# A change to a kernel

A Trainium2 kernel in Tile. Each change is traced through the code before it is run; then its result is given, and at the end why.

## The inputs

From the reference program:

~~~python
D_MODEL = 1024
BATCH = 1
SEQ = 256
DEPTH = 2
GRID_W = 64
CTX_LEN = 256
N_MIXERS = 2
N_HEADS = 16
N_KV_HEADS = 4
HEAD_DIM = D_MODEL // N_HEADS
GROUP = N_HEADS // N_KV_HEADS
Q_DIM = N_HEADS * HEAD_DIM
KV_DIM = N_KV_HEADS * HEAD_DIM
WINDOW = 128
BLOCK = 128
ROPE_THETA = 10000.0
ROPE_QUARTER = HEAD_DIM // 4
CONV_WIDTH = 3
D_FF = 2816
N_MOD = 9
RMS_EPS = 1e-6
NEG_INF = -1e30
HALF_STEP = 0.5
kernel_name = 'hybrid_shortconv_swa_macaron_dit'
_drawn_inputs = setup_inputs
def setup_inputs(seed: int = 0) -> dict:
    key = jax.random.key(seed)
    ks = jax.random.split(key, 16)
    n_conv = (DEPTH + 1) // N_MIXERS
    n_attn = DEPTH // N_MIXERS
    def w(k, shape, fan_in, gain=1.0):
        return gain * fan_in ** -0.5 * jax.random.normal(k, shape, jnp.float32)
    return {
        'x': jax.random.normal(ks[0], (BATCH, SEQ, D_MODEL), jnp.float32),
        'c': jax.random.normal(ks[1], (BATCH, D_MODEL), jnp.float32),
        'ctx': jax.random.normal(ks[2], (BATCH, CTX_LEN, D_MODEL), jnp.float32),
        'c_ctx': jax.random.normal(ks[3], (D_MODEL,), jnp.float32),
        'w_mod': w(ks[4], (DEPTH, D_MODEL, N_MOD * D_MODEL), D_MODEL, 0.5),
        'b_mod': 0.02 * jax.random.normal(ks[5], (DEPTH, N_MOD * D_MODEL), jnp.float32),
        'norm_g': 1.0 + 0.05 * jax.random.normal(ks[6], (DEPTH, 6, D_MODEL), jnp.float32),
        'ffn_w_gu': w(ks[7], (DEPTH, 2, D_MODEL, 2 * D_FF), D_MODEL),
        'ffn_w_down': w(ks[8], (DEPTH, 2, D_FF, D_MODEL), D_FF),
        'conv_w_in': w(ks[9], (n_conv, D_MODEL, 3 * D_MODEL), D_MODEL),
        'conv_w': w(ks[10], (n_conv, CONV_WIDTH, D_MODEL), CONV_WIDTH),
        'conv_w_out': w(ks[11], (n_conv, D_MODEL, D_MODEL), D_MODEL),
        'attn_w_qkv': w(ks[12], (n_attn, D_MODEL, Q_DIM + 2 * KV_DIM), D_MODEL),
        'attn_w_o': w(ks[13], (n_attn, Q_DIM, D_MODEL), Q_DIM),
        'attn_sink': 0.5 * jax.random.normal(ks[14], (n_attn, N_HEADS), jnp.float32),
    }
def setup_inputs(seed=0):
    import zlib
    import numpy as np
    out = dict(_drawn_inputs(seed))
    spreads = {}
    factors = {'attn_sink': 8.0}
    for name, (base, spread) in spreads.items():
        noise = np.random.default_rng([zlib.crc32(name.encode()), seed]).standard_normal(out[name].shape)
        drawn = base * np.exp(spread * noise) if base else spread * noise
        out[name] = __import__('jax').numpy.asarray(drawn.astype(out[name].dtype))
    for name, factor in factors.items():
        out[name] = (out[name] * factor).astype(out[name].dtype)
    return out
~~~

## The kernel

This version passes the check below. Parts that the changes do not touch are left out, as marked.

~~~python
from contextlib import ExitStack
import numpy as np
import concourse.bass as bass
import concourse.bacc as bacc
import concourse.tile as tile
from concourse import mybir
from concourse.bass_utils import run_bass_kernel_spmd
from concourse.masks import make_identity
F32 = mybir.dt.float32
F32R = mybir.dt.float32r
BF16 = mybir.dt.bfloat16
AF = mybir.ActivationFunctionType
ALU = mybir.AluOpType
AX = mybir.AxisListType
P = 128
D = 1024
KT = D // P
S = 256
N = 2 * S
DFF = 2816
FT = DFF // P
CHUNKS = {0: ((0, 7), (7, 14), (14, 22)), 2: ((0, 7), (7, 14), (14, 22)), 3: ((0, 7), (7, 14), (14, 22))}
HQ, HKV, HD = 16, 4, 64
GRID_W = 64
EPS = 1e-6
SLOT = 8
RING = 8
DOTS = [0, 3, 4, 5]
PAIRS = [1, 2, 6, 7]
ORDER = "ddwxzwdwdwswdwwsddwdss"
START = "c0 d000 d010 c1 d001 r0 d011 s0 r1 p0 s1 r2 p1 n04 d301 n06 n10 r3 n02 n00 n14 r4 d310 h0 t0 d400 r5 . d401 h1 d311 n12 d300 d411 h2 d410 . h3 r6 d500 r7 d510 h4 . t1 d501 d511 . n16 h5 h6 . h7 . . ."
RAW = 3
TAIL = [[[(0, 1), (2, 3), (4, 5), (6, 7)], [(0,), (1,), (2,), (3,), (4,), (5,), (6,), (7,)]], [[(0, 1), (2,), (3,), (4,), (5,), (6,), (7,)], [(0,), (1,), (2,), (3,), (4,), (5,), (6,), (7,)]], [[(0, 1), (2, 3), (4,), (5,), (6,), (7,)], [(0, 1), (2, 3), (4,), (5,), (6,), (7,)]], [[(0, 1), (2, 3), (4,), (5,), (6,), (7,)], [(0,), (1,), (2,), (3,), (4,), (5,), (6,), (7,)]]]
HEADS = [[[], []], [[(0, 1), (2,), (3,)], [(0,), (1,), (2,), (3,)]], [[(0, 1), (2,), (3,)], [(0,), (1,), (2,), (3,)]], [[], []]]
CONV_HEAD = 2
AT_TAIL = [(2.34, 3.97, 15.14, 16.36), (2.26, 3.97, 15.49, 17.43), (2.59, 3.6, 14.42, 17.25), (2.03, 2.96, 12.85, 16.35)]
AT_HEAD = [(2.1, 4.38, 12.64, 12.75), (3.64, 4.86, 13.86, 15.27), (3.45, 5.01, 14.82, 16.43), (1.54, 2.67, 12.39, 14.05)]
NMODS = (7, 6, 15)
PACE = 1
QUERIES = [(0, 1), (2, 3), (4,), (5,)]
LATE = 16
TURN = 3
SPARE = (0, 1, 0, 1, 0)
ATT = "s0 q6 s0 q7 x0 p s1 p s1 t00 x1 s2 r0 t01 t02 r1 s2 t03 v00 s3 v01 t10 t11 v02 s3 t12 v03 t13 v10 v11 t20 v12 s4 t21 v20 s4 v13 t22 t23 s5 t30 v21 s5 t31 v22 v30 v23 t32 t33 s6 t40 v31 s6 t41 v40 v32 o000 o001 t42 v41 v33 t43 o002 s7 t50 t51 o003 v50 v42 v43 s7 t52 t60 o010 v51 t53 t61 v52 v60 o011 t62 v53 t70 v61 t71 v62 t72 v70 t63 o012 v71 v63 t73 o013 v72 v73 o100 o101 o102 o103"
EXPT = 1
SCALE = "VAAG"
POOL = {0, 256, 2, 3, 1, 259, 260, 263, 264, 147, 148, 155, 156, 163, 165, 169, 170, 173, 176, 177, 178, 179, 54, 56, 58, 60, 61, 64, 68, 71, 72, 78, 91, 92, 94, 95, 223, 97, 99, 230, 103, 104, 233, 106, 235, 108, 236, 240, 114, 243, 245, 246, 247, 248, 249, 255}
X = slice(0, S)
Z = slice(S, N)
ALL = slice(0, N)
MODS = [(0, 1, 1), (0, 0, 1), (0, 2, 1), (0, 4, 1), (0, 3, 1), (0, 5, 1), (0, 7, 1), (0, 6, 1), (0, 8, 1),
        (1, 1, 1), (1, 0, 1), (1, 2, 1), (1, 4, 1), (1, 3, 1), (1, 5, 0), (1, 7, 0), (1, 6, 0), (1, 8, 0)]
def q_perm():
    heads = []
    for t in range(8):
        p, j = divmod(t, 4)
        heads += [8 * p + j, 8 * p + 4 + j]
    return np.concatenate([np.arange(h * HD, (h + 1) * HD) for h in heads])
def tiles_of(w):
    k, m = w.shape
    return w.reshape(k // P, P, m // P, P).transpose(2, 0, 1, 3)
def slots_of(seq):
    n = seq.shape[0]
    return seq.reshape(n // SLOT, SLOT, P, P).transpose(0, 2, 1, 3).reshape(n // SLOT, P, SLOT * P)
def halves_of(w):
    k = w.shape[0] // P
    return w.reshape(k // 2, 2, P, 2, 512).transpose(3, 0, 2, 1, 4).reshape(k, P, D)
def ffn_slots(w_gu, w_down, chunks):
    gu = tiles_of(w_gu)
    dn = tiles_of(w_down)
    out = []
    for a, b in chunks:
        out.append(slots_of(np.stack([gu[a:b], gu[FT + a:FT + b]], 1).reshape(-1, P, P)))
        out.append(slots_of(dn[:, a:b].reshape(-1, P, P)))
    return out
def lay_out(i):
    f = np.float32
    w = []
    w += ffn_slots(i["ffn_w_gu"][0, 0], i["ffn_w_down"][0, 0], CHUNKS[0])
    w[0][:4] = slots_of(w[0][:4].reshape(4, P, KT, P).transpose(2, 0, 1, 3).reshape(-1, P, P))
    ci = tiles_of(i["conv_w_in"][0]).reshape(3, 8, KT, P, P)
    w.append(slots_of(ci[[1, 2, 0]].transpose(1, 0, 2, 3, 4).reshape(-1, P, P)))
    w.append(slots_of(tiles_of(i["conv_w_out"][0]).reshape(-1, P, P)))
    w += ffn_slots(i["ffn_w_gu"][0, 1], i["ffn_w_down"][0, 1], CHUNKS[2])
    w += ffn_slots(i["ffn_w_gu"][1, 0], i["ffn_w_down"][1, 0], CHUNKS[3])
    qkv = i["attn_w_qkv"][0]
    pm = q_perm()
    q = slots_of(tiles_of(qkv[:, pm]).reshape(-1, P, P))
    v = qkv[:, D + 256:].reshape(2, 4, P, 256).transpose(0, 2, 1, 3).reshape(2, P, 1024)
    w += [q[:6], slots_of(tiles_of(qkv[:, D:D + 256]).reshape(-1, P, P)), v, q[6:]]
    w.append(halves_of(i["attn_w_o"][0][pm]))
    gu = tiles_of(i["ffn_w_gu"][1, 1]).reshape(2, FT, KT, P, P)
    w.append(slots_of(gu.transpose(1, 0, 2, 3, 4).reshape(-1, P, P)))
    w.append(halves_of(i["ffn_w_down"][1, 1]))
    wst = np.concatenate(w, 0)
    wm = i["w_mod"].reshape(2, D, 9, D).transpose(0, 2, 3, 1)
    wm = np.stack([wm[l, c] for l, c, _ in MODS]).reshape(len(MODS), KT, P, D)
    front = wm[:2].copy()
    wm[0] = front[:, DOTS].transpose(1, 0, 2, 3).reshape(KT, P, D)
    wide = front[:, PAIRS].reshape(2, 2, 2, P, KT, P).transpose(1, 4, 5, 0, 2, 3).reshape(2, 4, 2, P, 512)
    wm[1] = wide.transpose(0, 1, 3, 2, 4).reshape(KT, P, D)
    bm = i["b_mod"].reshape(2, 9, KT, P)
    bm = np.stack([bm[l, c] for l, c, _ in MODS]).transpose(2, 0, 1)
    ng = i["norm_g"].reshape(12, KT, P).transpose(2, 0, 1)
    cw = i["conv_w"][0].reshape(3, KT, P).transpose(2, 0, 1)
    xz = np.concatenate([i["x"][0], i["ctx"][0]], 0).reshape(N, KT, P).transpose(2, 1, 0)
    d = np.arange(HD)
    axis, half, quar = d // 32, (d // 16) % 2, d % 16
    tok = np.arange(S)
    inv = f(10000.0) ** (-(np.arange(16, dtype=f)) / f(16))
    pos = np.stack([(tok // GRID_W).astype(f), (tok % GRID_W).astype(f)])
    ang = pos[axis] * inv[quar][:, None]
    cos = np.tile(np.cos(ang), (2, 1)).astype(f)
    sin = np.tile(np.sin(ang), (2, 1)).astype(f)
    rot = np.zeros((P, P), f)
    for o in range(P):
        if half[o % HD] == 0:
            rot[o + 16, o] = -1.0
        else:
            rot[o - 16, o] = 1.0
    a = np.arange(P)
    m0 = np.where(a[None, :] <= a[:, None], 0.0, -1e30).astype(f)
    m1 = np.where(a[:, None] <= a[None, :], 0.0, -1e30).astype(f)
    cst = np.concatenate([cos, sin, cos * f(HD ** -0.5), sin * f(HD ** -0.5), rot, m0, m1], 1)
    cc = np.stack([i["c"].reshape(D), i["c_ctx"].reshape(D)])
    cp = cc.reshape(2, KT, P).transpose(2, 1, 0)
    vec = np.concatenate([cp.reshape(P, -1), bm.reshape(P, -1), ng.reshape(P, -1), cw.reshape(P, -1)], 1)
    arrays = dict(xz=xz, wst=wst, wmd=wm.reshape(-1, P, D), vec=vec, cst=cst, cc=cc.reshape(1, 2 * D),
                  snk=i["attn_sink"].reshape(1, HQ))
    return {k: np.ascontiguousarray(a) for k, a in arrays.items()}
CUTS = [(0, slice(0, 512)), (1, slice(0, 512)), (1, slice(0, S)), (1, slice(S, 512))]
class Kernel:
    def __init__(self, ctx, tc, a):
# ... lines 134 to 136 left out
        self.cp = ent(tc.tile_pool(name="cp", bufs=1))
        self.ring = ent(tc.tile_pool(name="ring", bufs=RING))
        self.wk = ent(tc.tile_pool(name="wk", bufs=2))
        self.ps = ent(tc.tile_pool(name="ps", bufs=4, space=bass.MemoryType.PSUM))
        self.st = ent(tc.tile_pool(name="st", bufs=2, space=bass.MemoryType.PSUM))
        self.ut = ent(tc.tile_pool(name="ut", bufs=2, space=bass.MemoryType.PSUM))
        self.slot_at = 0
        self.slots = {}
# ... lines 145 to 149 left out
        cp = self.cp
        crow = []
        for v in range(2):
            t = self.ring.tile([1, D], F32, name="crow", tag="raw", bufs=RAW)
# ... lines 154 to 156 left out
        self.vec = cp.tile([P, nvec], F32, name="vec")
# ... lines 158 to 163 left out
        self.xra = cp.tile([P, KT, N], F32, name="xr")
        self.xr = [self.xra[:, k] for k in range(KT)]
        self.one = cp.tile([P, 1], F32, name="one")
        nc.gpsimd.memset(self.one, 1.0)
        self.mean = cp.tile([P, 1], F32, name="mean")
        nc.gpsimd.memset(self.mean, 1.0 / D)
        self.mhalf = cp.tile([P, 2], F32, name="mhalf")
        nc.gpsimd.memset(self.mhalf, -0.5)
        self.ident = cp.tile([P, P], F32, name="ident")
        make_identity(nc, self.ident)
        self.sp = cp.tile([P, KT, 2], F32, name="sp")
        nc.scalar.activation(self.sp.rearrange("p k v -> p (k v)"), self.vec[:, 0:n0], AF.Silu)
        self.sc = [cp.tile([P, D], F32, name=f"sc{v}", tag=f"sc{v}") for v in range(2)]
        self.crow = crow
    def silu_rows(self, v):
        nc = self.nc
        for q in range(2):
            b = self.bank()
            nc.tensor.matmul(b, self.one[0:1, :].to_broadcast([1, P]), self.crow[v][:, q * 512:(q + 1) * 512], start=True, stop=True)
            nc.scalar.activation(self.sc[v][:, q * 512:(q + 1) * 512], b, AF.Silu)
    def load(self):
# ... lines 185 to 187 left out
        raw = self.ring.tile([P, SLOT * P], F32, name="raw", **(dict(tag="wmd", bufs=2) if spare else dict(tag="raw", bufs=RAW)))
        sub = nc.gpsimd if s in POOL else nc.vector
# ... lines 190 to 192 left out
        hi = self.ring.tile([P, SLOT * P], F32R, name="whi", tag="whi")
        lo = self.ring.tile([P, SLOT * P], F32R, name="wlo", tag="wlo")
        nc.scalar.activation(hi, raw, AF.Copy)
        d = sub.tensor_tensor(lo, raw, hi.bitcast(F32), ALU.subtract)
        if s in self.late:
            self.keep(d)
        return hi, lo
    def wslot(self, s):
        if s not in self.slots:
            assert s == self.slot_at, (s, self.slot_at)
            self.slots = {q: v for q, v in self.slots.items() if q > s - 12}
            self.slots[s] = self.load()
        return self.slots[s]
    def wtile(self, base, i):
        if base == 0 and i < 4 * KT:
            i = i % KT * 4 + i // KT
        s, j = divmod(i, SLOT)
        hi, lo = self.wslot(base + s)
        return hi[:, j * P:(j + 1) * P], lo[:, j * P:(j + 1) * P]
    def mod_fetch(self):
        m, j = divmod(self.mod_at, KT)
        self.mod_at += 1
        wt = self.ring.tile([P, D], F32, name="wmd", tag="wmd", bufs=2)
        self.nc.sync.dma_start(out=wt, in_=self.a["wmd"][m * KT + j])
        self.mod_due = (m, j, wt)
    def mod_step(self, last=False):
# ... lines 219 to 227 left out
        if j == 0:
            self.mods[l, c] = [self.cp.tile([P, KT], F32, name=f"mod{l}_{c}_{v}") for v in range(1 + both)]
# ... lines 230 to 239 left out
    def dot(self, wt, v, b, out):
        junk = self.wk.tile([P, D], BF16, name="junk", tag="junk", bufs=1)
        self.keep(self.nc.vector.tensor_tensor_reduce(junk, wt, self.sc[v], 1.0, b, ALU.mult, ALU.add, out))
    def keep(self, inst):
        self.tc.stamp_issue_order_token(inst.ins, "kept")
    def mods_until(self, n):
        while self.mod_at < n * KT:
            self.mod_step()
        if self.mod_due is not None:
            self.mod_step(True)
    def rms_of(self, parts, keep=lambda i: i):
        nc = self.nc
        prb = self.st.tile([P, 512], F32, name="prb", tag="st")
        pst = prb[:, S:S + 2]
        last = len(parts) - 1
# ... lines 255 to 257 left out
        ms = self.wk.tile([P, 2], F32, name="ms", tag="ms")
        keep(nc.vector.tensor_scalar(ms, pst, EPS, None, ALU.add))
        r = self.wk.tile([P, 2], F32, name="rr", tag="rr")
        nc.gpsimd.tensor_tensor(r, ms, self.mhalf, ALU.pow)
        return prb, r
    def spread(self, prb, r):
        for t in range(2):
            self.nc.tensor.transpose(prb[:, t * P:(t + 1) * P], r[:, t:t + 1].to_broadcast([P, P]), self.ident)
        return prb[:, :S]
    def half_bank(self):
        return self.ut.tile([P, 512], F32, name="ut", tag="ut")[:, :S]
    def new_h(self):
        self.h = [(self.cp.tile([P, N], F32R, name=f"hh{k}", tag=f"hh{k}"),
                   self.cp.tile([P, N], F32R, name=f"hl{k}", tag=f"hl{k}")) for k in range(KT)]
    def norms(self, v, y, parts, nxt):
        nc = self.nc
        sl = (X, Z)[v]
        pr = self.rms_of(parts)
# ... lines 276 to 278 left out
        for k in range(0, KT, 2):
            u = self.ut.tile([P, 512], F32, name="ut", tag="ut").rearrange("p (a s) -> p a s", a=2)
# ... lines 281 to 283 left out
            if k == 0:
                acc = sq = self.wk.tile([P, 2, S], F32, name="acc", tag="junk", bufs=1)
            else:
                sq = self.wk.tile([P, 2, S], F32, name="sq", tag="sq")
# ... lines 288 to 293 left out
        pr = self.rms_of([acc[:, 0]])
# ... lines 295 to 305 left out
    @staticmethod
    def weave(works, chain=None, at=()):
        at, t = list(at), 0.0
        for w in works:
            for us in w:
                t += us
                while at and t >= at[0]:
                    at.pop(0)
                    next(chain, None)
        for _ in chain or ():
            pass
    def groups(self, jobs, sl, rhs, base):
        nc = self.nc
        n = sl.stop - sl.start
        last = len(rhs) - 1
        for i, (rhi, rlo) in enumerate(rhs):
            for pt, w in jobs:
                whi, wlo = self.wtile(base, w + i)
                nc.tensor.matmul(pt[:, :n], whi, rhi[:, sl], start=i == 0, stop=False)
                nc.tensor.matmul(pt[:, :n], wlo, rhi[:, sl], start=False, stop=False)
                nc.tensor.matmul(pt[:, :n], whi, rlo[:, sl], start=False, stop=i == last)
            yield 3 * len(jobs) * n / 2350
    def bank(self):
        return self.ps.tile([P, 512], F32, name="mm", tag="mm")
    def hilo(self, pair, sl, src, sub=None, keep=False):
        hi, lo = pair
        self.nc.scalar.activation(hi[:, sl], src, AF.Copy)
        i = (sub or self.nc.vector).tensor_tensor(lo[:, sl], src, hi[:, sl].bitcast(F32), ALU.subtract)
        if keep:
            self.keep(i)
    def new_act(self, n):
        return [(self.cp.tile([P, N], F32R, name=f"ah{k}", tag=f"ah{k}"),
                 self.cp.tile([P, N], F32R, name=f"al{k}", tag=f"al{k}")) for k in range(n)]
    def new_y(self):
        return self.cp.tile([P, KT, N], F32, name="y", tag="y")
    def gate_up(self, sl, base, ms, act):
        nc = self.nc
        n = sl.stop - sl.start
        banks = [self.bank() for _ in range(2 * len(ms))]
        tiles = [(2 * m + q) * KT for m in ms for q in range(2)]
        if len(ms) == 1 and sl is ALL:
            for b, w in zip(banks, tiles):
                yield from self.groups([(b, w)], sl, self.h, base)
        else:
            for w in tiles:
                self.wtile(base, w)
            yield from self.groups(list(zip(banks, tiles)), sl, self.h, base)
        for i, m in enumerate(ms):
            pg, pu = banks[2 * i:2 * i + 2]
            sg = self.wk.tile([P, N], F32, name="sg", tag="tmp", bufs=3)
            nc.scalar.activation(sg[:, :n], pg[:, :n], AF.Silu)
            pr = self.wk.tile([P, N], F32, name="pr", tag="tmp", bufs=3)
            self.keep(nc.vector.tensor_mul(pr[:, :n], pu[:, :n], sg[:, :n]))
            self.hilo(act[m], sl, pr[:, :n], keep=True)
    def project(self, sl, base, ms, nk, act, y, part, fin=None):
        banks = [self.bank() for _ in ms]
        assert len(act) == nk
        for m in ms:
            self.wtile(base, m * nk + nk - 1)
        yield from self.groups([(p, m * nk) for p, m in zip(banks, ms)], sl, act, base)
        for p, m in zip(banks, ms):
            self.projected(sl, p, m, y, part, fin)
    def projected(self, sl, p, m, y, part, fin):
# ... lines 369 to 375 left out
        if part in ("last", "only"):
            parts, coef = fin
            if m == 0:
                parts.append(self.wk.tile([P, S], F32, name="accy", tag="accy0" if sl is X else "accy1", bufs=1))
                sq = parts[0]
            else:
                sq = self.wk.tile([P, S], F32, name="sqy", tag="sqy")
# ... lines 383 to 385 left out
            nc.scalar.activation(ym, ym, AF.Copy, scale=coef[:, m:m + 1])
    def tail(self, l, j, base, nk, act, y, part, nxt):
        coef = self.mods[l, 3 * j + 2]
        parts = [[], []]
        self.new_h()
        works = [[self.project(sl, base, ms, nk, act, y, part, (parts[v], coef[v])) for ms in TAIL[3 * l + j][v]]
                 for v, sl in enumerate((X, Z))]
        self.weave(works[0])
        self.weave(works[1], self.norms(0, y, parts[0], nxt), AT_TAIL[3 * l + j])
        return self.norms(1, y, parts[1], nxt)
    def pacer(self, nmods, njobs):
        todo = nmods * KT - self.mod_at
        state = [0, 0]
        def pace(weight=1):
            state[0] += weight
            while state[1] < min(todo, -(-todo * state[0] // njobs)):
                self.mod_step()
                state[1] += 1
        return pace
    def ffn(self, l, j, nxt, nmods, pending):
        base = self.slot_at if pending else 0
        m0 = sum(map(len, HEADS[3 * l + j - 1][0])) if pending else 2
        pace = self.pacer(nmods, PACE * (22 - m0) + 16)
        for ci, (a, b) in enumerate(CHUNKS[3 * l + j]):
            nk = b - a
            if ci == 0 and not pending:
                start = self.start()
                next(start)
            act = self.new_act(nk)
            if ci > 0:
                m0 = 0
            elif pending:
                self.weave([self.gate_up(X, base, ms, act) for ms in HEADS[3 * l + j - 1][0]], pending, AT_HEAD[3 * l + j - 1])
                self.weave([self.gate_up(Z, base, ms, act) for ms in HEADS[3 * l + j - 1][1]])
            else:
                for _ in self.gate_up(ALL, base, range(m0), act):
                    next(start, None)
            for m in range(m0, nk):
                self.weave([self.gate_up(ALL, base, [m], act)])
                pace(PACE)
            base += 2 * nk
            y = y if ci else self.new_y()
            part = ("first", "mid", "last")[ci]
            if ci < 2:
                for m in range(KT):
# ... lines 431 to 437 left out
    def row(self, coef, q, out):
        pt = self.st.tile([P, 512], F32, name="rt", tag="st")
        for j in range(4):
            k = 4 * q + j
            self.nc.tensor.transpose(pt[:, j * P:(j + 1) * P], coef[:, k:k + 1].to_broadcast([P, P]), self.ident)
        self.nc.scalar.activation(out, pt.rearrange("p (a s) -> p a s", a=2), AF.Copy)
    def token_major(self, b):
        self.xt[b] = [self.cp.tile([P, 512], F32, name="xt", tag=f"hh{4 + 2 * b + n}") for n in range(2)]
        for n in range(2):
            pt = self.st.tile([P, 512], F32, name="xp", tag="st")
            for j in range(4):
                self.nc.tensor.transpose(pt[:, j * P:(j + 1) * P], self.xr[4 * n + j][:, b * P:(b + 1) * P], self.ident)
            self.nc.vector.tensor_copy(self.xt[b][n], pt)
    def mean_square(self, src, ss, n):
        junk = self.wk.tile([P, 512], F32, name="sqt", tag="junk", bufs=1)
        self.nc.scalar.activation(junk[:, :src.shape[1]], src, AF.Square, scale=D ** -0.5, accum_out=ss[:, n:n + 1])
    def inv_rms(self, ss, keep=lambda i: i):
        ms = self.wk.tile([P, 1], F32, name="ms", tag="ms")
        keep(self.nc.vector.scalar_tensor_tensor(ms, ss[:, 0:1], EPS, ss[:, 1:2], ALU.add, ALU.add))
        if ss.shape[1] == 3:
            keep(self.nc.vector.tensor_add(ms, ms, ss[:, 2:3]))
        r = self.wk.tile([P, 1], F32, name="rr", tag="rr")
        self.nc.gpsimd.tensor_tensor(r, ms, self.mhalf[:, 0:1], ALU.pow)
        return r
    def part_of(self, n, bank, row, ss, y, keep=lambda i: i):
        self.mean_square(bank, ss, n)
        r = self.inv_rms(ss, keep) if n == 1 else None
        keep(self.nc.vector.tensor_mul(y.rearrange("p (a s) -> p a s", a=2), bank.rearrange("p (a s) -> p a s", a=2), row[n]))
        return r
    def last_part(self, product, banks, row, ss, y, keep=lambda i: i):
        for q in range(2):
            c = slice(q * S, (q + 1) * S)
            bank = banks[q][:, :S]
            product(bank, c)
            self.mean_square(bank, ss, 1 + q)
            if q == 1:
                r = self.inv_rms(ss, keep)
            keep(self.nc.vector.tensor_mul(y[:, c], bank, row[1][:, q]))
        return r
    def conv(self, l, nxt, nmods, pending):
        nc = self.nc
        base = self.slot_at
        act = self.new_act(KT)
        y = self.new_y()
        pace = self.pacer(nmods, KT - CONV_HEAD)
        def mix(sl, m, cg, u, b):
            n = sl.stop - sl.start
            nh = n // S
            cs = self.wk.tile([P, N], F32, name="sg", tag="tmp", bufs=3)
            nc.scalar.activation(cs[:, :n], cg[:, :n], AF.Copy)
            cu = self.wk.tile([P, nh, S + 2], F32, name="cu", tag="sq" if nh == 2 else "sqy")
            nc.vector.memset(cu[:, :, 0:S + 2:S + 1], 0.0)
            v3 = lambda t: t[:, :n].rearrange("p (h s) -> p h s", h=nh)
            nc.vector.tensor_mul(cu[:, :, 1:S + 1], v3(u), v3(cs))
            t = self.wk.tile([P, N], F32, name="pr", tag="tmp", bufs=3)
            nc.scalar.activation(v3(t), cu[:, :, 0:S], AF.Identity, scale=self.cw(0, m))
            nc.vector.scalar_tensor_tensor(v3(t), cu[:, :, 1:S + 1], self.cw(1, m), v3(t), ALU.mult, ALU.add)
            nc.vector.scalar_tensor_tensor(v3(t), cu[:, :, 2:S + 2], self.cw(2, m), v3(t), ALU.mult, ALU.add)
            nc.vector.tensor_mul(t[:, :n], b[:, :n], t[:, :n])
            self.hilo(act[m], sl, t[:, :n])
        def channel(sl, m):
            ps = [self.bank() for _ in range(3)]
            jobs = [(p, (3 * m + q) * KT) for q, p in enumerate(ps)]
            if sl is ALL:
                for q in jobs:
                    yield from self.groups([q], sl, self.h, base)
            else:
                for _, w in jobs:
                    self.wtile(base, w)
                yield from self.groups(jobs, sl, self.h, base)
            mix(sl, m, *ps)
        m0 = CONV_HEAD
# ... lines 510 to 517 left out
    def attention(self, pending):
        nc, cp, wk = self.nc, self.cp, self.wk
        base = self.slot_at
        act = [(cp.tile([P, N], F32R, name=f"ah{k}", tag=f"ah{k}"),
                cp.tile([P, N], F32R, name=f"al{k}", tag=f"al{k}")) for k in range(KT)]
        rt = self.ring.tile([P, 4, S], F32, name="rtab", tag="raw", bufs=RAW)
        nc.sync.dma_start(out=rt, in_=self.a["cst"][:, :4 * S].rearrange("p (a s) -> p a s", a=4))
        rtab = [rt[:, 0:2], rt[:, 2:4]]
        msk = wk.tile([P, 3 * P], F32, name="msk", tag="junk", bufs=1)
        nc.scalar.dma_start(out=msk, in_=self.a["cst"][:, 4 * S:])
        rot = wk.tile([P, P], F32, name="rot", tag="tmp", bufs=3)
        nc.scalar.activation(rot, msk[:, 0:P], AF.Copy)
        mib = wk.tile([P, 3 * P], BF16, name="mib", tag="tmp", bufs=3)
        mkb, idb = mib[:, :2 * P], mib[:, 2 * P:]
        nc.vector.tensor_copy(mkb, msk[:, P:])
        nc.vector.tensor_copy(idb, self.ident)
        snk = cp.tile([P, HQ], F32, name="snk")
        nc.scalar.dma_start(out=snk, in_=self.a["snk"].partition_broadcast(P))
        kt = []
        for i in range(2):
            t = cp.tile([P, 2, N], F32R, name="kt", tag=f"sc{i}")
            kt.append((t[:, 0], t[:, 1]))
        def rope(p, pair, tab):
            if next(odd) % 2:
                t, u = (wk.tile([P, S], F32, name=n, tag="sqy") for n in ("t1", "t3"))
            else:
                t, u = (lambda w: (w[:, 0], w[:, 1]))(wk.tile([P, 2, S], F32, name="t1", tag="tmp", bufs=3))
            nc.scalar.activation(t, p[:, X], AF.Copy)
            nc.gpsimd.tensor_tensor(u, t, tab[:, 0], ALU.mult)
            yield
            pr = self.bank()
            nc.tensor.matmul(pr[:, X], rot, t, start=True, stop=True)
            t2 = wk.tile([P, S], F32, name="t2", tag="accy0", bufs=1)
# ... lines 551 to 555 left out
        turning, odd = [], iter(range(1 << 30))
        def project(ts, sl, first, done):
            banks = [self.bank() for _ in ts]
            for i in range(len(ts)):
                self.wtile(base, (first + i) * KT)
            for i, us in enumerate(self.groups([(b, (first + j) * KT) for j, b in enumerate(banks)], sl, self.h, base)):
                if i == TURN and turning:
                    next(turning.pop(0), None)
                yield us
            for t, b in zip(ts, banks):
                done(t, b)
        def query(ts, first):
            def done(t, b):
                turning.append(rope(b, act[t], rtab[1]))
                next(turning[-1])
            return project(ts, X, first, done)
        def keyx(ts, first):
            def done(t, b):
                turning.append(rope(b, kt[t], rtab[0]))
                next(turning[-1])
            return project(ts, X, first, done)
        def keyz(ts, first):
            return project(ts, Z, first, lambda t, b: self.hilo(kt[t], Z, b[:, :S]))
        self.weave([query(ts, ts[0]) for ts in QUERIES] + [keyx((0,), 6), keyx((1,), 7)],
# ... lines 580 to 584 left out
        vt = cp.tile([P, 2, 4, HKV, P], F32R, name="vt", tag="y")
# ... lines 586 to 591 left out
        for t in range(4):
# ... lines 593 to 603 left out
            if t == EXPT:
                nc.scalar.activation(wk.tile([P, 1], F32, name="tb", bufs=1), self.one, AF.Exp, scale=dh.bitcast(F32)[:, 0, 0:1])
# ... lines 606 to 608 left out
        def scores(i):
            p2, qb, jp = units[i]
            m4, s4, n4, es, r4 = (wk.tile([P, 4], F32, name=n, tag=n, bufs=3) for n in ("m4", "s4", "n4", "es", "r4"))
            pe = [None] * 4
            if i % 3 == 1:
                spare = [self.ring.tile([P, 2, 2, S], F32, name="pe", tag="wmd", bufs=2) for _ in range(2)]
            rows = [slice(e * HD, (e + 1) * HD) for e in range(2)]
            qs = slice(qb * P, (qb + 1) * P)
            for jj in range(2):
# ... lines 618 to 624 left out
                for e in range(2):
# ... lines 626 to 631 left out
                    elif i % 3 == 2:
                        pe[c] = cp.tile([P, 2, S], F32, name="pe", tag=f"hh{c}")
# ... lines 634 to 653 left out
        def turn(i, kc):
            pe = soft[i]
            tp = self.ut.tile([P, 512], F32, name="tp", tag="ut")
            for c in range(4):
                nc.tensor.transpose(tp[:, c * P:(c + 1) * P], pe[c][:, kc // 2, kc % 2 * P:(kc % 2 + 1) * P], self.ident)
            q = 2 * kc
            th = cp.tile([P, 512], F32R, name="th", tag=f"hl{q}")
            tl = cp.tile([P, 512], F32R, name="tl", tag=f"hl{q + 1}")
            self.hilo((th, tl), ALL, tp)
            turned[i].append((th, tl))
        def values(i, kc):
            p2, qb, jp = units[i]
            if kc == 0:
                po[i] = self.st.tile([P, 512], F32, name="po", tag="st")[:, :S]
# ... lines 668 to 679 left out
        base_o = base + 2
        def out(b, n, bank, part=None):
            for k in range(KT) if part is None else range(2 * part, 2 * part + 2):
                wh, wl = (w[:, k % 2 * 512:(k % 2 + 1) * 512] for w in self.wslot(base_o + 4 * n + k // 2))
                oh, ol = (w[:, S + b * P:S + (b + 1) * P] for w in act[k])
                nc.tensor.matmul(bank, oh, wh, start=k == 0, stop=False)
                nc.tensor.matmul(bank, oh, wl, start=False, stop=False)
                nc.tensor.matmul(bank, ol, wh, start=False, stop=k == KT - 1)
        st = wk.tile([P, 8], F32, name="ss", bufs=1)
        ss = [[st[:, 4 * b + 2 * i:4 * b + 2 * i + 2] for i in range(2)] for b in range(2)]
        ys = {}
        def out_part(b, n, bank, keep=lambda i: i):
            ys[b, n] = wk.tile([P, 512], F32, name="yt", tag="sq")
            return self.part_of(n, bank, rows[0], ss[b][0], ys[b, n], keep)
        def residual(b, r, keep=lambda i: i):
            for n in range(2):
                x = self.xt[b][n]
                keep(nc.vector.scalar_tensor_tensor(x, ys[b, n], r, x, ALU.mult, ALU.add))
                self.mean_square(x, ss[b][1], n)
            r = self.inv_rms(ss[b][1], keep)
            dg = wk.tile([P, P], F32, name="dgx", tag="sqy")
            keep(nc.vector.tensor_scalar(dg, self.ident, r, None, ALU.mult))
            return dg
        def modulate(dgs):
            a, sh = self.mods[1, 7][0], self.mods[1, 6][0]
            pts = [(self.ut, self.st)[q % 2].tile([P, 2, S], F32, name="hp", tag=("ut", "st")[q % 2]) for q in range(4)]
# ... lines 706 to 711 left out
            for k in range(KT):
# ... lines 713 to 715 left out
                u = wk.tile([P, S], F32, name="u", tag="sqy")
# ... lines 717 to 719 left out
        def late_query(t):
            self.weave([query((t,), t - 6)])
        def rope_step():
            if turning:
                next(turning.pop(0), None)
        def row(j):
            self.row(self.mods[1, (5, 8)[j // 2]][0], j % 2, rows[j // 2][j % 2])
        def out_step(b, n, part):
            if part == 0:
                banks[b, n] = self.bank()
            out(b, n, banks[b, n], part)
            if part == 3:
                r = out_part(b, n, banks[b, n])
                if n == 1:
                    dgs.append(residual(b, r))
# ... lines 735 to 740 left out
        hs = [cp.tile([P, N], F32R, name="h4", tag=f"hl{k}") for k in range(KT)]
# ... lines 742 to 745 left out
        bank = self.bank()
# ... lines 747 to 755 left out
    def last_ffn(self, base, row):
        nc, cp, wk = self.nc, self.cp, self.wk
        act = []
        for m in range(FT):
            if m < 20:
                t = cp.tile([P, N], F32R, name="a4", tag=f"ah{m}" if m < 8 else f"al{m - 8}" if m < 16 else f"hh{m - 16}")
                act.append((t[:, :S], t[:, S:]))
            else:
                t = cp.tile([P, 2, S], F32R, name="a4", tag=f"sc{m - 20}")
                act.append((t[:, 0], t[:, 1]))
        yt = cp.tile([P, 2, 2, 512], F32, name="yt", tag="y")
# ... lines 767 to 769 left out
        st = wk.tile([P, 5], F32, name="ss", bufs=1)
        ss = [st[:, 0:2], st[:, 2:5]]
        def product(k, n, b, bank, c=slice(0, 512)):
            s = base + n * FT // 2 + k // 2
            wh, wl = (w[:, k % 2 * 512:(k % 2 + 1) * 512][:, c] for w in self.wslot(s))
            oh, ol = (w[:, b * P:(b + 1) * P] for w in act[k])
            nc.tensor.matmul(bank, oh, wh, start=k == 0, stop=False)
            nc.tensor.matmul(bank, oh, wl, start=False, stop=False)
            nc.tensor.matmul(bank, ol, wh, start=False, stop=k == FT - 1)
        def finish(b, r, cuts):
            for i, (n, c) in enumerate(cuts):
                x = self.xt[b][n][:, c]
                y = yt[:, b, n, c]
                if i < 2:
                    nc.vector.scalar_tensor_tensor(x, y, r, x, ALU.mult, ALU.add)
                else:
                    nc.scalar.activation(y, y, AF.Copy, scale=r)
                    nc.gpsimd.tensor_tensor(x, x, y, ALU.add)
                nc.sync.dma_start(out=self.a["out"][b * P:(b + 1) * P, n * 512 + c.start:n * 512 + c.stop], in_=x)
# ... lines 789 to 795 left out
        quarters = [self.bank(), self.st.tile([P, 512], F32, name="lb", tag="st")]
# ... lines 797 to 804 left out
        def rest(bank, c):
            for k in range(LATE, FT):
                product(k, 1, 1, bank, c)
        finish(1, self.last_part(rest, quarters, row, ss[1], yt[:, 1, 1]), CUTS[:1] + CUTS[2:])
    def start(self):
        nc = self.nc
        xn = self.new_y()
        b1 = self.cp.tile([P, KT, 1], F32, name="b1")
        nc.vector.tensor_scalar(b1[:, :, 0], self.bm(0), 1.0, None, ALU.add)
        sca = self.cp.tile([P, KT, 2], F32, name="sca")
        shi = self.cp.tile([P, KT, 2], F32, name="shi")
        self.new_h()
        def fetch(i, tag, bufs):
            wt = self.ring.tile([P, D], F32, name="wmd", tag=tag, bufs=bufs)
            self.keep(nc.sync.dma_start(out=wt, in_=self.a["wmd"][i]))
            return wt
        def fetch_late(i):
            for j in range(2):
                wt = self.cp.tile([P, 512], F32, name="wmq", tag=f"a{'hl'[j]}{i}")
                self.keep(nc.sync.dma_start(out=wt, in_=self.a["wmd"][KT + i, :, j * 512:(j + 1) * 512]))
                yield wt
# ... lines 826 to 845 left out
        def stats(v):
            h = (X, Z)[v]
            sq = [self.cp.tile([P, 2, S], F32, name="sq0", tag=f"a{'hl'[v]}{i}") for i in range(4)]
            for i in range(4):
                nc.scalar.activation(sq[i], self.xra[:, 2 * i:2 * i + 2, h], AF.Square)
            for i, q in ((0, 1), (2, 3), (0, 2)):
                keep(dve.tensor_add(sq[i], sq[i], sq[q]))
            keep(dve.tensor_add(sq[0][:, 0], sq[0][:, 0], sq[0][:, 1]))
            root[v] = self.rms_of([sq[0][:, 0]], keep)
        def spread(v):
            r = self.spread(*root[v])
            root[v] = r.rearrange("p (a s) -> p a s", a=1).to_broadcast([P, 2, S])
        def norm(v, k):
            h = (X, Z)[v]
            keep(dve.tensor_mul(xn[:, k:k + 2, h], self.xra[:, k:k + 2, h], root[v]))
        sums = {}
        def rows(a, b):
            for i in range(a, b):
                if i % KT == 0:
                    sums[i // KT] = self.ut.tile([P, 512], F32, name="ws", tag="ut")
                nc.tensor.matmul(sums[i // KT][0:2, :], self.sp[:, i % KT], wide[i], start=i % KT == 0,
                                 stop=i % KT == KT - 1)
        def turn(p):
            row = self.wk.tile([2, N], F32, name="row", tag="tmp", bufs=3)
            nc.scalar.activation(row, sums[p][0:2, :], AF.Copy)
            pt = self.st.tile([P, 512], F32, name="pt", tag="st")
            for j in range(4):
                nc.tensor.matmul(pt[:, 2 * j:2 * j + 2], row[:, j * P:(j + 1) * P], self.ident[0:2, 0:2], start=True,
                                 stop=True)
            k = slice(PAIRS[2 * p], PAIRS[2 * p] + 2)
            v = pt[:, 0:8].rearrange("p (c k v) -> p c k v", c=2, v=2)
            for t, i, b in ((sca, 0, b1[:, k, :]), (shi, 1, self.bm(1)[:, k].rearrange("p (k o) -> p k o", o=1))):
                keep(dve.tensor_add(t[:, k, :], v[:, i], b.to_broadcast([P, 2, 2])))
            g = self.g(0, 0)[:, k].rearrange("p (k o) -> p k o", o=1)
            keep(dve.tensor_mul(sca[:, k, :], sca[:, k, :], g.to_broadcast([P, 2, 2])))
        def dot(k, i, v):
            t, b = ((sca, b1[:, k]), (shi, self.bm(1)[:, k:k + 1]))[i]
            self.dot(dots[2 * DOTS.index(k) + i], v, b, t[:, k, v:v + 1])
            if i == 0:
                keep(dve.tensor_mul(t[:, k, v:v + 1], t[:, k, v:v + 1], self.g(0, 0)[:, k:k + 1]))
        def h(k):
            t = self.wk.tile([P, N], F32, name="sq", tag="sq")
            for v, sl in enumerate((X, Z)):
                nc.scalar.activation(t[:, sl], xn[:, k, sl], AF.Identity, scale=sca[:, k, v:v + 1],
                                     bias=shi[:, k, v:v + 1])
            self.hilo(self.h[k], ALL, t, keep=True)
# ... lines 892 to 899 left out
    def build(self):
        p = self.ffn(0, 0, (0, 1), NMODS[0], None)
        p = self.conv(0, (0, 2), NMODS[1], p)
        p = self.ffn(0, 2, (1, 0), NMODS[2], p)
        p = self.ffn(1, 0, (1, 1), 18, p)
        self.last_ffn(*self.attention(p))
        assert self.slot_at == self.a["wst"].shape[0], self.slot_at
        assert self.mod_at == len(MODS) * KT
def build(nc, shapes):
    a = {n: nc.dram_tensor("in_" + n, s, F32, kind="ExternalInput").ap() for n, s in shapes.items()}
    a["out"] = nc.dram_tensor("out_y", (S, D), F32, kind="ExternalOutput").ap()
    with tile.TileContext(nc, schedule_with_timeline_sim=True) as tc, ExitStack() as ctx:
        ctx.enter_context(tc.manual_schedule(engines={mybir.EngineType.PE}))
        Kernel(ctx, tc, a).build()
def kernel(**inputs):
    arrays = lay_out({k: np.asarray(v) for k, v in inputs.items()})
    nc = bacc.Bacc("TRN2", target_bir_lowering=False, num_devices=1)
    build(nc, {n: v.shape for n, v in arrays.items()})
    r = run_bass_kernel_spmd(nc, [{"in_" + n: v for n, v in arrays.items()}], core_ids=[0])
    y = r.results[0]["out_y"]
    return y.reshape(1, S, D)
~~~

## The check

Each version is built for the chip and then run in the instruction-level simulator with its race detector on. The run must end, and the outputs must be finite and agree with the reference within bounds. A version can fail by a data race, a semaphore race, a deadlock, NaN or inf, wrong values, a read of memory that it has not written, or a refusal by the build. The simulator fills memory that was never written with NaN and refuses most reads of bytes that still belong to an earlier tile. Tile gives a tile its slot at its first write; tiles of one tag take their slots in the order in which the code first writes them, while other ready work may be reordered; a deadlock over slots is found when the kernel is built.

## Change 1, to the kernel above

~~~diff
--- before.py
+++ after.py
@@ -19,7 +19,9 @@
 N = 2 * S
 DFF = 2816
 FT = DFF // P
-CHUNKS = {0: ((0, 7), (7, 14), (14, 22)), 2: ((0, 7), (7, 14), (14, 22)), 3: ((0, 7), (7, 14), (14, 22))}
+CHUNKS = {0: ((0, 7), (7, 14), (14, 22)), 2: ((0, 7), (7, 14), (14, 22)), 3: ((0, 6), (6, 14), (14, 22))}
+SEVEN = {3: 4}
+POOLED = (3, 4, 5)
 HQ, HKV, HD = 16, 4, 64
 GRID_W = 64
 EPS = 1e-6
@@ -29,7 +31,7 @@
 PAIRS = [1, 2, 6, 7]
 ORDER = "ddwxzwdwdwswdwwsddwdss"
 START = "c0 d000 d010 c1 d001 r0 d011 s0 r1 p0 s1 r2 p1 n04 d301 n06 n10 r3 n02 n00 n14 r4 d310 h0 t0 d400 r5 . d401 h1 d311 n12 d300 d411 h2 d410 . h3 r6 d500 r7 d510 h4 . t1 d501 d511 . n16 h5 h6 . h7 . . ."
-RAW = 3
+RAW = 6
 TAIL = [[[(0, 1), (2, 3), (4, 5), (6, 7)], [(0,), (1,), (2,), (3,), (4,), (5,), (6,), (7,)]], [[(0, 1), (2,), (3,), (4,), (5,), (6,), (7,)], [(0,), (1,), (2,), (3,), (4,), (5,), (6,), (7,)]], [[(0, 1), (2, 3), (4,), (5,), (6,), (7,)], [(0, 1), (2, 3), (4,), (5,), (6,), (7,)]], [[(0, 1), (2, 3), (4,), (5,), (6,), (7,)], [(0,), (1,), (2,), (3,), (4,), (5,), (6,), (7,)]]]
 HEADS = [[[], []], [[(0, 1), (2,), (3,)], [(0,), (1,), (2,), (3,)]], [[(0, 1), (2,), (3,)], [(0,), (1,), (2,), (3,)]], [[], []]]
 CONV_HEAD = 2
@@ -65,12 +67,17 @@
 def halves_of(w):
     k = w.shape[0] // P
     return w.reshape(k // 2, 2, P, 2, 512).transpose(3, 0, 2, 1, 4).reshape(k, P, D)
-def ffn_slots(w_gu, w_down, chunks):
+def ffn_slots(w_gu, w_down, chunks, seven=FT):
     gu = tiles_of(w_gu)
     dn = tiles_of(w_down)
     out = []
     for a, b in chunks:
-        out.append(slots_of(np.stack([gu[a:b], gu[FT + a:FT + b]], 1).reshape(-1, P, P)))
+        c = min(max(a, seven), b)
+        if a < c:
+            out.append(slots_of(np.stack([gu[a:c], gu[FT + a:FT + c]], 1).reshape(-1, P, P)))
+        for m in range(c, b, 2):
+            for f, k in ((FT, 0), (0, 0), (0, 4), (FT, 4)):
+                out.append(slots_of(gu[f + m:f + m + 2, k:k + 4].reshape(-1, P, P)))
         out.append(slots_of(dn[:, a:b].reshape(-1, P, P)))
     return out
 def lay_out(i):
@@ -82,7 +89,7 @@
     w.append(slots_of(ci[[1, 2, 0]].transpose(1, 0, 2, 3, 4).reshape(-1, P, P)))
     w.append(slots_of(tiles_of(i["conv_w_out"][0]).reshape(-1, P, P)))
     w += ffn_slots(i["ffn_w_gu"][0, 1], i["ffn_w_down"][0, 1], CHUNKS[2])
-    w += ffn_slots(i["ffn_w_gu"][1, 0], i["ffn_w_down"][1, 0], CHUNKS[3])
+    w += ffn_slots(i["ffn_w_gu"][1, 0], i["ffn_w_down"][1, 0], CHUNKS[3], SEVEN[3])
     qkv = i["attn_w_qkv"][0]
     pm = q_perm()
     q = slots_of(tiles_of(qkv[:, pm]).reshape(-1, P, P))
@@ -196,6 +203,18 @@
         d = sub.tensor_tensor(lo, raw, hi.bitcast(F32), ALU.subtract)
         if s in self.late:
             self.keep(d)
+        return hi, lo
+    def raw(self, s):
+        assert s == self.slot_at, (s, self.slot_at)
+        self.slot_at += 1
+        raw = self.ring.tile([P, SLOT * P], F32, name="raw", tag="raw", bufs=RAW)
+        self.nc.sync.dma_start(out=raw, in_=self.a["wst"][s])
+        return raw
+    def split(self, src, sub=None):
+        hi = self.ring.tile([P, SLOT * P], F32R, name="whi", tag="whi")
+        lo = self.ring.tile([P, SLOT * P], F32R, name="wlo", tag="wlo")
+        self.nc.scalar.activation(hi, src, AF.Copy)
+        (sub or self.nc.vector).tensor_tensor(lo, src, hi.bitcast(F32), ALU.subtract)
         return hi, lo
     def wslot(self, s):
         if s not in self.slots:
@@ -352,11 +371,99 @@
             yield from self.groups(list(zip(banks, tiles)), sl, self.h, base)
         for i, m in enumerate(ms):
             pg, pu = banks[2 * i:2 * i + 2]
-            sg = self.wk.tile([P, N], F32, name="sg", tag="tmp", bufs=3)
+            sg = self.wk.tile([P, N], F32, name="sg", tag="tmp", bufs=4)
             nc.scalar.activation(sg[:, :n], pg[:, :n], AF.Silu)
-            pr = self.wk.tile([P, N], F32, name="pr", tag="tmp", bufs=3)
+            pr = self.wk.tile([P, N], F32, name="pr", tag="tmp", bufs=4)
             self.keep(nc.vector.tensor_mul(pr[:, :n], pu[:, :n], sg[:, :n]))
             self.hilo(act[m], sl, pr[:, :n], keep=True)
+    def forms(self):
+        nc, ring = self.nc, self.ring
+        hf = self.cp.tile([P, KT, N], F32, name="hf", tag="y")
+        for k in (4, 0, 5, 1, 6, 2, 7, 3):
+            hi, lo = (t.bitcast(F32) for t in self.h[k])
+            (nc.gpsimd if k % 4 in (1, 3) else nc.vector).tensor_tensor(hf[:, k], hi, lo, ALU.add)
+        fx, fz, bx, bz = (hf[:, k:k + 4, h] for k in (0, 4) for h in (X, Z))
+        tiles = [[ring.tile([P, 4, S], F32R, name="tf", tag=t) for t in ("whi", "wlo")] for _ in range(3)]
+        front = [[t[:, Z] for t in self.h[k]] for k in range(4)]
+        nc.vector.tensor_tensor(fx, fx, fz, ALU.subtract)
+        nc.vector.tensor_tensor(fz, bz, fz, ALU.subtract)
+        nc.scalar.activation(tiles[0][0], fz, AF.Copy)
+        nc.vector.tensor_tensor(tiles[0][1], fz, tiles[0][0].bitcast(F32), ALU.subtract)
+        nc.vector.scalar_tensor_tensor(bz, fx, -1.0, bz, ALU.mult, ALU.subtract)
+        nc.scalar.activation(tiles[1][0], bz, AF.Copy)
+        nc.vector.tensor_tensor(tiles[1][1], bz, tiles[1][0].bitcast(F32), ALU.subtract)
+        for k, (hi, lo) in enumerate(front):
+            nc.scalar.activation(hi, fx[:, k], AF.Copy)
+            nc.vector.tensor_tensor(lo, fx[:, k], hi.bitcast(F32), ALU.subtract)
+        nc.vector.scalar_tensor_tensor(bx, bz, -1.0, bx, ALU.mult, ALU.subtract)
+        nc.scalar.activation(tiles[2][0], bx, AF.Copy)
+        nc.vector.tensor_tensor(tiles[2][1], bx, tiles[2][0].bitcast(F32), ALU.subtract)
+        t3, t2, t4 = ([(hi[:, k], lo[:, k]) for k in range(4)] for hi, lo in tiles)
+        b11, b21, b22 = ([(hi[:, h], lo[:, h]) for hi, lo in self.h[k:k + 4]] for k, h in ((0, X), (4, X), (4, Z)))
+        return b11, t3, t2, b21, [tuple(f) for f in front], t4, b22
+    def pair(self, s, forms, act):
+        nc = self.nc
+        b11, t3, t2, b21, t1, t4, b22 = forms
+        gp = lambda i: nc.gpsimd if i in POOLED else None
+        def product(bank, w, rhs, first=False):
+            hi, lo = w
+            for m in range(2):
+                out = bank[:, m * S:(m + 1) * S]
+                for k in range(4):
+                    c = slice((4 * m + k) * P, (4 * m + k + 1) * P)
+                    rh, rl = rhs[k]
+                    mm = lambda w, r, start=False, stop=False: nc.tensor.matmul(out, w, r, start=start, stop=stop, skip_group_check=True)
+                    mm(hi[:, c], rh, start=first and m == 0 and k == 0)
+                    mm(lo[:, c], rh)
+                    mm(hi[:, c], rl, stop=k == 3)
+        tmp = lambda name, tag, **kw: self.wk.tile([P, N], F32, name=name, tag=tag, **kw)
+        a11 = self.raw(s)
+        w = self.split(a11, gp(0))
+        ba = self.bank()
+        product(ba, w, b11, True)
+        yield
+        up = tmp("up", "tmp", bufs=4)
+        nc.scalar.activation(up, ba, AF.Copy)
+        a21 = self.raw(s + 1)
+        s3 = self.ring.tile([P, SLOT * P], F32, name="raw", tag="raw", bufs=RAW)
+        nc.vector.tensor_add(s3, a11, a21)
+        w = self.split(s3, gp(1))
+        a22 = self.raw(s + 2)
+        nc.vector.tensor_add(a21, a21, a22)
+        bb = self.bank()
+        product(bb, w, t3, True)
+        gz = tmp("gz", "tmp", bufs=4)
+        nc.scalar.activation(gz, bb, AF.Copy)
+        nc.vector.tensor_add(a11, a21, a11)
+        w = self.split(a11, gp(2))
+        product(ba, w, t2)
+        gx = tmp("gx", "sq")
+        nc.scalar.activation(gx, ba, AF.Copy)
+        a12 = self.raw(s + 3)
+        w = self.split(a12, gp(3))
+        bc = self.bank()
+        product(bc, w, b21, True)
+        nc.vector.tensor_add(up, up, bc)
+        w = self.split(a21, gp(4))
+        product(ba, w, t1)
+        nc.vector.tensor_add(gz, gz, ba)
+        nc.scalar.activation(gz, gz, AF.Silu, scale=-1.0)
+        w = self.split(a22, gp(5))
+        product(bb, w, t4)
+        nc.vector.tensor_add(gx, gx, bb)
+        nc.scalar.activation(gx, gx, AF.Silu, scale=-1.0)
+        nc.vector.tensor_add(a12, a11, a12)
+        w = self.split(a12, gp(6))
+        yield
+        product(ba, w, b22)
+        nc.vector.tensor_mul(up, up, gx)
+        nc.vector.tensor_mul(gz, gz, ba)
+        for m in range(2):
+            c = slice(m * S, (m + 1) * S)
+            for t, h in ((up, X), (gz, Z)):
+                hi, lo = act[m]
+                nc.scalar.activation(hi[:, h], t[:, c], AF.Copy)
+                nc.vector.tensor_tensor(lo[:, h], t[:, c], hi[:, h].bitcast(F32), ALU.subtract)
     def project(self, sl, base, ms, nk, act, y, part, fin=None):
         banks = [self.bank() for _ in ms]
         assert len(act) == nk
@@ -406,6 +513,7 @@
         base = self.slot_at if pending else 0
         m0 = sum(map(len, HEADS[3 * l + j - 1][0])) if pending else 2
         pace = self.pacer(nmods, PACE * (22 - m0) + 16)
+        forms = None
         for ci, (a, b) in enumerate(CHUNKS[3 * l + j]):
             nk = b - a
             if ci == 0 and not pending:
@@ -420,9 +528,23 @@
             else:
                 for _ in self.gate_up(ALL, base, range(m0), act):
                     next(start, None)
-            for m in range(m0, nk):
+            seven = SEVEN.get(3 * l + j, FT) - a
+            for m in range(m0, min(nk, seven)):
                 self.weave([self.gate_up(ALL, base, [m], act)])
                 pace(PACE)
+            if seven < nk and forms is None:
+                forms = self.forms()
+            last = None
+            for m in range(max(m0, seven), nk, 2):
+                p = self.pair(base + 2 * m, forms, act[m:m + 2])
+                next(p)
+                for _ in last or ():
+                    pass
+                next(p)
+                last = p
+                pace(2 * PACE)
+            for _ in last or ():
+                pass
             base += 2 * nk
             y = y if ci else self.new_y()
             part = ("first", "mid", "last")[ci]
@@ -483,13 +605,13 @@
         def mix(sl, m, cg, u, b):
             n = sl.stop - sl.start
             nh = n // S
-            cs = self.wk.tile([P, N], F32, name="sg", tag="tmp", bufs=3)
+            cs = self.wk.tile([P, N], F32, name="sg", tag="tmp", bufs=4)
             nc.scalar.activation(cs[:, :n], cg[:, :n], AF.Copy)
             cu = self.wk.tile([P, nh, S + 2], F32, name="cu", tag="sq" if nh == 2 else "sqy")
             nc.vector.memset(cu[:, :, 0:S + 2:S + 1], 0.0)
             v3 = lambda t: t[:, :n].rearrange("p (h s) -> p h s", h=nh)
             nc.vector.tensor_mul(cu[:, :, 1:S + 1], v3(u), v3(cs))
-            t = self.wk.tile([P, N], F32, name="pr", tag="tmp", bufs=3)
+            t = self.wk.tile([P, N], F32, name="pr", tag="tmp", bufs=4)
             nc.scalar.activation(v3(t), cu[:, :, 0:S], AF.Identity, scale=self.cw(0, m))
             nc.vector.scalar_tensor_tensor(v3(t), cu[:, :, 1:S + 1], self.cw(1, m), v3(t), ALU.mult, ALU.add)
             nc.vector.scalar_tensor_tensor(v3(t), cu[:, :, 2:S + 2], self.cw(2, m), v3(t), ALU.mult, ALU.add)
@@ -525,9 +647,9 @@
         rtab = [rt[:, 0:2], rt[:, 2:4]]
         msk = wk.tile([P, 3 * P], F32, name="msk", tag="junk", bufs=1)
         nc.scalar.dma_start(out=msk, in_=self.a["cst"][:, 4 * S:])
-        rot = wk.tile([P, P], F32, name="rot", tag="tmp", bufs=3)
+        rot = wk.tile([P, P], F32, name="rot", tag="tmp", bufs=4)
         nc.scalar.activation(rot, msk[:, 0:P], AF.Copy)
-        mib = wk.tile([P, 3 * P], BF16, name="mib", tag="tmp", bufs=3)
+        mib = wk.tile([P, 3 * P], BF16, name="mib", tag="tmp", bufs=4)
         mkb, idb = mib[:, :2 * P], mib[:, 2 * P:]
         nc.vector.tensor_copy(mkb, msk[:, P:])
         nc.vector.tensor_copy(idb, self.ident)
@@ -541,7 +663,7 @@
             if next(odd) % 2:
                 t, u = (wk.tile([P, S], F32, name=n, tag="sqy") for n in ("t1", "t3"))
             else:
-                t, u = (lambda w: (w[:, 0], w[:, 1]))(wk.tile([P, 2, S], F32, name="t1", tag="tmp", bufs=3))
+                t, u = (lambda w: (w[:, 0], w[:, 1]))(wk.tile([P, 2, S], F32, name="t1", tag="tmp", bufs=4))
             nc.scalar.activation(t, p[:, X], AF.Copy)
             nc.gpsimd.tensor_tensor(u, t, tab[:, 0], ALU.mult)
             yield
@@ -866,7 +988,7 @@
                 nc.tensor.matmul(sums[i // KT][0:2, :], self.sp[:, i % KT], wide[i], start=i % KT == 0,
                                  stop=i % KT == KT - 1)
         def turn(p):
-            row = self.wk.tile([2, N], F32, name="row", tag="tmp", bufs=3)
+            row = self.wk.tile([2, N], F32, name="row", tag="tmp", bufs=4)
             nc.scalar.activation(row, sums[p][0:2, :], AF.Copy)
             pt = self.st.tile([P, 512], F32, name="pt", tag="st")
             for j in range(4):
@@ -913,7 +1035,7 @@
         Kernel(ctx, tc, a).build()
 def kernel(**inputs):
     arrays = lay_out({k: np.asarray(v) for k, v in inputs.items()})
-    nc = bacc.Bacc("TRN2", target_bir_lowering=False, num_devices=1)
+    nc = bacc.Bacc("TRN2", target_bir_lowering=False, num_devices=1, dynamic_dma_scratch_size=1024)
     build(nc, {n: v.shape for n, v in arrays.items()})
     r = run_bass_kernel_spmd(nc, [{"in_" + n: v for n, v in arrays.items()}], core_ids=[0])
     y = r.results[0]["out_y"]
~~~

### Trace

1. The diff, hunk by hunk.
   - Constants: `CHUNKS[3]` becomes 6, 8, 8. `SEVEN = {3: 4}` and `POOLED` are new. `RAW` goes from 3 to 6.
   - `ffn_slots`: for m ≥ `seven`, each pair of m becomes four slots. `lay_out` passes `SEVEN[3]`.
   - `raw` and `split`: load and split weights outside `wslot` (tags `raw`, `whi`, `wlo`).
   - Tag `tmp`: bufs 3 to 4 in `gate_up`, `mix`, `attention`, `rope`, `turn`.
   - `forms`: `hf` in tag `y`, six tiles in `whi`/`wlo`, rewrites the Z half of `self.h[0..3]`.
   - `pair`: seven products per two m, up to three `mm` banks, tiles in `tmp` and `sq`.
   - `ffn`: loops over pairs.
   - `Bacc(...)`: `dynamic_dma_scratch_size=1024`.

2. Layout. In the third ffn, chunk (0,6) has c = 4: m 0..3 give 4·2·8/8 = 8 slots, then m = 4 gives four slots. `pair(base + 2 * m)` with m = 4 is base+8, which agrees. Chunk (6,14) has seven = 4−6 = −2, so the plain loop `range(0, -2)` is empty, pairs run at 0, 2, 4, 6, and slots are base+0, 4, 8, 12; the last read is base+15, and `base += 2 * nk` gives 16. Chunk (14,22) is the same with seven = −10. Within a slot the order is (m, k), so column `(4 * m + k) * P` is the right tile. With `seven=FT`, c = b and the old layout comes out. Total slots stay at 66, so the final assert on `slot_at` is undisturbed.

3. Does `raw` keep the order assert? The first `next(p)` takes s; the rest of `last` takes none; the second takes s+1, s+2, s+3. The next pair starts at s+4. `wslot(base)` of the down weights then finds `slot_at` equal to base+2nk.

4. Is the algebra right, given that sums stand where Winograd has differences? Rows are up (1) and gate (2), columns X and Z. `forms`: `fx` = B11−B12 = −T1; `fz` = B22−B12 = T3, taken before `bz` changes; `bz` = −fx−B22 = −T2; `bx` = T2−B21 = T4. Negate the up row: S1 = A21+A22, S2 = S1+A11, `s3` = −S3, A12+S2 = −S4.
   - `ba` = A11·B11, copied to `up`; plus S2·(−T2) gives −U2, copied to `gx`.
   - `bb` = s3·T3 = −P7, copied to `gz`.
   - `up` += A12·B21 gives C11, the up X result.
   - `ba` += S1·(−T1); `gz` + `ba` = −C22, and `Silu` with `scale=-1.0` restores the sign.
   - `bb` += A22·T4; `gx` + `bb` = −C21, again restored.
   - `ba` += (−S4)·B22 gives −(C12 of the negated row), which is the true up Z.

   `up * gx` goes to X and `gz * ba` to Z, both correct.

5. PSUM bits. `start=first and m == 0 and k == 0` fires once per bank. The PSUM page of the Trainium skill says that a first matmul clears the bits of its whole 2 KiB bank on the quadrants it writes, and a later one overwrites where the bit is clear. Columns 256..511 (m = 1) are therefore overwritten first, then summed; later products without start find all bits set and add. Engine reads leave the bits alone. Each VectorE instruction has at most one PSUM input (`bc`, `ba` or `bb`), and no Pool instruction touches PSUM. Stale data cannot enter.

6. Are in-place raw tiles read too late? `a11` is split first, then read by `s3`, then overwritten by `tensor_add(a11, a21, a11)` after `a21` has become S1. `a22` is never altered before its split. `a12` is split as itself (3), then becomes a11+a12 and is split again (6). Each reader precedes the writer in program order, and Tile tracks these hazards on one tile.

7. Rewriting `self.h[0..3]` Z. The Z head (m 0..3) has run in `weave` before `forms`, and `hf` is read from h before the rewrite. After it, only pairs use `self.h`: `b11` is front X, `b21` back X, `b22` back Z, all untouched. The rewritten Z half is `t1`. The tail's `new_h` follows the last pair.

8. Tag `y`, one buffer. `hf` waits for the earlier `y`, whose readers are in `pending`, exhausted by `weave`. This ffn's `new_y` comes after all of `forms`, and no pair reads `hf`. Both are 16 KiB, and no cycle forms.

9. Deadlock over `whi`/`wlo`: 8 slots, three held by `forms` until the last pair. Would a strict rotation reach a held slot at the sixth split? The scheduler takes slots from a free pool; the passing code shows it too, since `rtab` sits in `raw` (then 3 slots) across all query loads. Five slots remain. A pair writes seven splits, and products follow in the same order, except that the next pair's a11 product precedes this pair's last: at most two must be held out of turn. A down project holds one or two. The tail keeps 8 slots over its X and Z passes, but the forms tiles end at the last pair, earlier in PE order.

10. Other tags. `raw`: five live per pair, plus the next a11, is six; every access of a pair's raw tiles precedes the next a11, so even fewer would move. `mm`: `ba`, `bb`, `bc` plus the next `ba` is four of four; `bb` and `bc` of the old pair are freed by work that needs nothing later. `tmp`: `up` and `gz`; the next `up` is written after `last` finishes. `sq`: one `gx` of 2048 bytes, within the 2064 of `cu`. None of these cycles.

11. Space. `raw` grows 3·4096 = 12288 bytes and `tmp` 2048, together 14336. The SBUF page of the Trainium skill puts the descriptor scratch at 16 KiB per partition; 1024 frees 15360 if the argument counts bytes per partition, more than the growth. The total cannot be formed. Every printed DMA issues from sync or scalar, which do not use those rings.

12. Legality. The F32R operands that `forms` and `split` make are written as F32R by activation or `tensor_tensor`; `hi[:, k]` of [P,4,S] is [P,256]; output is 256 fp32 in one bank. Pool adds and subtracts run SBUF to SBUF. Left-out lines of `load`, `projected`, `scores`, `ffn` and `mod_step` could hold a `tmp` use with another bufs value or affect `spare`; this stays unseen. Pace weights still sum to 18 + 16 = 34.

13. Weighing. No printed line shows a fault. The riskiest new access is the accumulation into `ba` over four products with one start; `start=first and m == 0 and k == 0` together with bank-wide clearing closes it. Next is the three-slot hold on `whi`, closed by free-pool allocation. What remains is the scratch argument and the reference bounds, where hi/lo splitting of the sums keeps the error small. The forecast is that the version passes.

Verdict before the run: it passes the check (chance of passing: 82 in 100).

### Result

The version passed the check.

## Why change 1 passed

A near version deadlocked:

~~~text
DeadlockException: Deadlock detected!
Tile hf_2687 (needed by I-2690, InstTensorTensor from kernel.py::384) is waiting for a slot of tag 'y' of pool 'cp' (bufs=1); all of that tag's slots are held by y_876.
Tile raw_2959 (needed by I-2960, InstDMACopy from kernel.py::197) is waiting for a slot of tag 'raw' (without tag= or offset=, a tile's tag is its name) of pool 'ring' (bufs=6); all of that tag's slots are held by raw_2744, raw_2750, raw_2815, raw_2821, raw_2887, raw_2893.
[cut]
~~~

From that version to this one:

~~~diff
--- before.py
+++ after.py
@@ -533,5 +533,5 @@
                 self.weave([self.gate_up(ALL, base, [m], act)])
                 pace(PACE)
-            if seven <= nk and forms is None:
+            if seven < nk and forms is None:
                 forms = self.forms()
             last = None
~~~

It holds because `forms` runs only where tag `y` can be freed. `hf` takes the single slot of `y`. In the third ffn, `seven` is 4 and `nk` is 6 at the first chunk, so `if seven < nk and forms is None:` fires before `new_y()`, and the earlier `y` is released by `pending`.

The other two ffns have no entry in `SEVEN`, so `seven` is 22 − a. At their last chunk it is 22 − 14 = 8, equal to `nk`: 8 < 8 is false.

With `<=` it was true, and `forms` ran there although its pair loop is empty. The running `y`, made in the first chunk, still had the last projection to serve. The message shows this: `hf_2687` waits for tag `y`, held by `y_876`, most likely in the first ffn. By the code's order, the `whi`/`wlo` tiles of `forms` come before those of the down weights, and they need `hf`. The later splits therefore stall, their raw tiles fill all 6 slots, and `raw_2959` waits. The projections that would release `y` never get weights.

The rule, from the text of the check and the message: same-tag tiles are first written in code order, so nothing can move when a new tile of a one-buffer tag is written ahead of the last use of its holder and that use needs tiles whose first writes come, in the order of their own tag, behind those of tiles that need the new one.

On a chip. No chip run of this version is shown, and a pass in the simulator leaves that open.

The trace in hindsight. The forecast was right. Step 8 decides the tag `y` case, but only for the third ffn: it closes with `new_y` coming after `forms` there. No step computes the gate in the other ffns, where 22 − 14 equals `nk` = 8 and the strict `<` alone keeps `forms` out; step 2 covers `seven=FT` for the layout only. Step 11 left the scratch argument open and step 12 the hidden `tmp` uses; the pass settles both for build and simulator. Step 9 rested on a scheduler taking slots from a free pool, and the build found no cycle.

To carry over. When a helper that takes a one-buffer tag is put behind a bound shared by several callers, evaluate the bound at each caller's last chunk, equality included, and check whether the tag's current tile is still in use there.
